# A change to a kernel

A Trainium2 kernel in Tile for eight cores. Each change is traced through the code before it is run; then its result is given, and at the end why.

## The inputs

From the reference program:

~~~python
D_MODEL = 1024
BATCH = 1
SEQ = 1024
DEPTH = 1
GRID_W = 64
CTX_LEN = 256
EPS = 1e-6
F_GROUPS = 4
F_GROUP_DIM = 128
F_WIDTH = F_GROUPS * F_GROUP_DIM
DN_HEADS = 4
DN_DK = 128
DN_DV = 128
DN_WIDTH = DN_HEADS * DN_DV
DN_CONV = 3
DN_CHUNK = 64
MLA_HEADS = 8
MLA_Q_LORA = 384
MLA_KV_LORA = 256
MLA_NOPE = 64
MLA_ROPE = 32
MLA_V = 64
MLA_WIDTH = MLA_HEADS * MLA_V
ROPE_BASE = 10000.0
Q_BLOCK = 128
N_BRANCH = 3
BRANCH_WIDTH = 512
IN_WIDTHS = (F_WIDTH, F_WIDTH,
             DN_HEADS * DN_DK, DN_HEADS * DN_DK, DN_WIDTH, DN_WIDTH, 4 * DN_HEADS,
             MLA_Q_LORA, MLA_KV_LORA, MLA_ROPE, MLA_WIDTH,
             N_BRANCH * D_MODEL)
D_IN = 2 * F_WIDTH + 2 * DN_HEADS * DN_DK + 2 * DN_WIDTH + 4 * DN_HEADS + MLA_Q_LORA + MLA_KV_LORA + MLA_ROPE + MLA_WIDTH + N_BRANCH * D_MODEL
kernel_name = 'hybrid_fourier_deltanet_mla_diffusion_trunk'
_drawn_inputs = setup_float32
def setup_float32(seed: int = 0) -> dict:
    key = jax.random.key(0)
    ks = jax.random.split(key, 24)
    f32 = jnp.float32
    def nrm(k, shape, fan_in):
        return jax.random.normal(k, shape, f32) * (fan_in ** -0.5)
    def gain(k, shape):
        return 1.0 + 0.02 * jax.random.normal(k, shape, f32)
    dt = jnp.exp(jax.random.uniform(ks[10], (DEPTH, 2, DN_HEADS), f32, math.log(1e-3), math.log(1e-1)))
    dn_dt_bias = dt + jnp.log(-jnp.expm1(-dt))
    dn_a_log = jnp.log(jax.random.uniform(ks[11], (DEPTH, 2, DN_HEADS), f32, 1.0, 16.0))
    return {
        'x': jax.random.normal(ks[0], (BATCH, SEQ, D_MODEL), f32),
        'c': jax.random.normal(ks[1], (BATCH, D_MODEL), f32),
        'ctx': jax.random.normal(ks[2], (BATCH, CTX_LEN, D_MODEL), f32),
        'c_ctx': jax.random.normal(ks[3], (D_MODEL,), f32),
        'w_mod': nrm(ks[4], (DEPTH, D_MODEL, 3 * D_MODEL), D_MODEL),
        'b_mod': 0.02 * jax.random.normal(ks[5], (DEPTH, 3 * D_MODEL), f32),
        'g_pre': gain(ks[6], (DEPTH, D_MODEL)),
        'g_post': gain(ks[7], (DEPTH, D_MODEL)),
        'w_in': nrm(ks[8], (DEPTH, D_MODEL, D_IN), D_MODEL),
        'f_w': nrm(ks[9], (DEPTH, F_GROUPS, F_GROUP_DIM, F_GROUP_DIM), F_GROUP_DIM),
        'dn_conv': nrm(ks[12], (DEPTH, DN_CONV, 2 * DN_HEADS * DN_DK + DN_WIDTH), DN_CONV),
        'dn_a_log': dn_a_log,
        'dn_dt_bias': dn_dt_bias,
        'dn_norm': gain(ks[13], (DEPTH, DN_DV)),
        'mla_q_norm': gain(ks[14], (DEPTH, MLA_Q_LORA)),
        'mla_w_uq': nrm(ks[15], (DEPTH, MLA_Q_LORA, MLA_HEADS * (MLA_NOPE + MLA_ROPE)), MLA_Q_LORA),
        'mla_kv_norm': gain(ks[16], (DEPTH, MLA_KV_LORA)),
        'mla_w_ukv': nrm(ks[17], (DEPTH, MLA_KV_LORA, MLA_HEADS * (MLA_NOPE + MLA_V)), MLA_KV_LORA),
        'w_branch': nrm(ks[18], (DEPTH, N_BRANCH, BRANCH_WIDTH, D_MODEL), BRANCH_WIDTH),
        'w_out': nrm(ks[19], (DEPTH, D_MODEL, D_MODEL), D_MODEL),
    }
def setup_float32(seed=0):
    import zlib
    import numpy as np
    out = dict(_drawn_inputs(seed))
    spreads = {}
    factors = {'g_pre': 3.803, 'g_post': 5.822, 'dn_norm': 7.34, 'mla_q_norm': 8.0, 'mla_kv_norm': 8.0}
    for name, (base, spread) in spreads.items():
        noise = np.random.default_rng([zlib.crc32(name.encode()), seed]).standard_normal(out[name].shape)
        drawn = base * np.exp(spread * noise) if base else spread * noise
        out[name] = jnp.asarray(drawn.astype(out[name].dtype))
    for name, factor in factors.items():
        out[name] = (out[name] * factor).astype(out[name].dtype)
    return out
def setup_inputs():
    return {k: jnp.asarray(v).astype(jnp.bfloat16) for k, v in setup_float32(0).items()}
~~~

## The kernel

This version passes the check below. Parts that the changes do not touch are left out, as marked.

~~~python
import numpy as np
import ml_dtypes
import concourse.bass as bass
from concourse import mybir
from concourse.libnrt import PhysicalAddress, TRN2_NUM_CORES_PER_NODE
from concourse.replica_groups import get_dma_mask_from_physical, logical_to_physical_core_id
BF = mybir.dt.bfloat16
F32 = mybir.dt.float32
HF = mybir.dt.float16
ACT = mybir.ActivationFunctionType
ALU = mybir.AluOpType
AX = mybir.AxisListType
MESH = ("core_a", "core_b", "hbm")
GROUPS = [list(range(8))]
O_FAX, O_FAZ, O_Q, O_DZ, O_AB, O_CQ, O_MZ, O_GATE = 0, 512, 1024, 2560, 3072, 3088, 3760, 4272
LEVELS = (1, 2, 4, 8, 16, 32, 64)
def input_shard_spec():
    return {"w_mod": (None, None, MESH), "b_mod": (None, MESH)}
def _tables():
    bf = ml_dtypes.bfloat16
    i = np.arange(128)
    eye = np.eye(128, dtype=np.float32)
# ... lines 23 to 43 left out
    row, col = np.repeat(np.arange(16), 64), np.tile(np.arange(64), 16)
# ... lines 45 to 47 left out
    kt = np.zeros((8, 128, 70), np.float32)
# ... lines 49 to 54 left out
        kt[r, r, 68] = 1.0
# ... lines 56 to 58 left out
DBG = None
def kernel(tc, ins, outs):
    nc = tc.nc
    dbg = DBG or (lambda *a: None)
# ... lines 63 to 75 left out
    with es:
        sb = es.enter_context(tc.sbuf_pool(name="sb", bufs=1))
        wk = es.enter_context(tc.sbuf_pool(name="wk", bufs=2))
        psp = es.enter_context(tc.psum_pool(name="psp", bufs=1))
        def ps(tag, dt=F32):
            return psp.tile([128, 512 if dt == F32 else 1024], dt, name="ps_" + tag, tag=tag, bufs=NB[tag])
        NST = 2
        NB = {"g": 4, "m": 2, "f": 2}
        V, S, G, T, SY = nc.vector, nc.scalar, nc.gpsimd, nc.tensor, nc.sync
        def mm(o, l, r, st, sp):
            return T.matmul(o, l, r, start=st, stop=sp)
        bmd = sb.tile([128, 3], BF, name="bmd")
        cc = sb.tile([128, 2, 8], BF, name="cc")
        SY.dma_start(out=cc[:, 0, :], in_=ins["c"][0].rearrange("(p k) -> p k", p=128))
        SY.dma_start(out=cc[:, 1, :], in_=ins["c_ctx"][:].rearrange("(p k) -> p k", p=128))
        wmod = sb.tile([128, 8, 384], BF, name="wmod", tag="wmsg")
        SY.dma_start(out=wmod[:], in_=ins["w_mod"][0].rearrange("(p k) n -> p k n", p=128))
        SY.dma_start(out=bmd[:], in_=ins["b_mod"][0].rearrange("(a p) -> p a", p=128))
        xo = sb.tile([128, 1024], BF, name="xo")
        SY.dma_start(out=xo[:], in_=x[0, bass.ds(pid * 128, 128), :])
        cb = sb.tile([128, 12 * 128], BF, name="cb")
        SY.dma_start(out=cb[:], in_=d_cbf[bass.ds(dr, 1), :, :].squeeze(0))
        vec = sb.tile([61, 128], BF, name="vec")
# ... lines 99 to 105 left out
        co = sb.tile([36, 1024], BF, name="co")
        spid = S.partition_id()
        for i, (src, a, m, n) in enumerate(((x, 1023, 128, 1024), (x, 128, 128, 1024), (ctx, 255, 32, 256), (ctx, 32, 32, 256))):
            q = (0, 1, 2, 35)[i]
            S.dma_start(out=co[q:q + 1, :], in_=src[0, bass.ds((spid * m + a) % n, 1), :])
        S.dma_start(out=co[3:35, :], in_=ctx[0, bass.ds(spid * 32, 32), :])
        kt = sb.tile([128, 70], F32, name="kt")
        SY.dma_start(out=kt[:], in_=d_kt[bass.ds(pid, 1), :, :].squeeze(0))
        ident = cb[:, 0:128]
        maskY = [cb[:, (1 + l) * 128:(2 + l) * 128] for l in range(7)]
        negN, negT = cb[:, 8 * 128:9 * 128], cb[:, 9 * 128:10 * 128]
        cd, sd = cb[:, 10 * 128:11 * 128], cb[:, 11 * 128:12 * 128]
        ones = sb.tile([128, 128], BF, name="ones")
        V.memset(ones[:], 1.0)
        ones128 = sb.tile([128, 128], BF, name="ones128")
        V.memset(ones128[:], 128.0)
        mhalf = sb.tile([128, 8], F32, name="mhalf")
        V.memset(mhalf[:], -0.5)
        def rsq(o, i, eps):
            V.tensor_scalar(out=o, in0=i, scalar1=eps, scalar2=None, op0=ALU.add)
            G.tensor_tensor(out=o, in0=o, in1=mhalf[:, 0:o.shape[-1]], op=ALU.pow)
        sc_c = sb.tile([128, 8, 2], BF, name="sc_c")
# ... lines 128 to 132 left out
        mod_me = sb.tile([128, 3, 2], F32, name="mod_me")
        V.tensor_tensor(out=mod_me[:], in0=pm[:, 0:6].rearrange("p (a b) -> p a b", b=2),
                        in1=bmd[:].unsqueeze(2).to_broadcast([128, 3, 2]), op=ALU.add)
        ss = sb.tile([128, 2], F32, name="ss")
        V.memset(ss[:, 1:2], 1.0)
        junk = sb.tile([128, 2, 1024], BF, name="junk", tag="plyo")
        S.activation(junk[:, 0, :], xo[:], ACT.Square, accum_out=ss[:, 0:1], scale=1.0 / 32)
        V.tensor_tensor_reduce(out=junk[0:36, 1, :], in0=co[:], in1=co[:], scale=1.0 / 1024, scalar=0.0,
                               op0=ALU.mult, op1=ALU.add, accum_out=ss[0:36, 1:2])
        rr = sb.tile([128, 2], F32, name="rr")
        mod = sb.tile([128, 8, 6], F32, name="mod")
# ... lines 144 to 148 left out
        dgo = sb.tile([128, 2, 128], HF, name="dgo")
# ... lines 150 to 153 left out
        vt = sb.tile([128, 61], F32, name="vt")
        V.tensor_copy(out=vt[:], in_=pv[:, 0:61])
        w_mla = sb.tile([128, 8, 688], BF, name="w_mla", tag="wmo")
        wqkv = sb.tile([128, 8, 1536], BF, name="wqkv", tag="wqpp")
# ... lines 158 to 165 left out
        cf = sb.tile([128, 384], F32, name="cf")
        SY.dma_start(out=cf[:], in_=d_cf[bass.ds(dr, 1), :, :].squeeze(0))
        alg = sb.tile([128, 1], BF, name="alg")
        dtb = sb.tile([128, 1], BF, name="dtb")
        SY.dma_start(out=alg[:], in_=ins["dn_a_log"][0].flatten()[bass.ds(pid, 1)].partition_broadcast(128))
        SY.dma_start(out=dtb[:], in_=ins["dn_dt_bias"][0].flatten()[bass.ds(pid, 1)].partition_broadcast(128))
        triA, triS, onesF = cf[:, 0:128], cf[:, 128:256], cf[:, 256:384]
        wuq = sb.tile([128, 3, 96], BF, name="wuq")
        SY.dma_start(out=wuq[:], in_=ins["mla_w_uq"][0][:, bass.ds(pid * 96, 96)].rearrange("(k p) c -> p k c", p=128))
        wukv = sb.tile([128, 2, 128], BF, name="wukv")
# ... lines 176 to 178 left out
        am = sb.tile([128, 8, 2], F32, name="am")
        V.scalar_tensor_tensor(out=am[:], in0=modv[:, 8:16, :], scalar=1.0,
                               in1=vt[:, 0:8].unsqueeze(2).to_broadcast([128, 8, 2]), op0=ALU.add, op1=ALU.mult)
        bm = modv[:, 0:8, :]
        ggp = sb.tile([128, 8], F32, name="ggp")
        V.tensor_tensor(out=ggp[:], in0=modv[:, 16:24, 0], in1=vt[:, 8:16], op=ALU.mult)
        hTo = sb.tile([128, 8, 164], HF, name="hTo")
        def affine(i, o, src, k, t):
            if i % 2 == 0:
                S.activation(o, src, ACT.Identity, bias=bm[:, k, t:t + 1], scale=am[:, k, t:t + 1])
            else:
                V.tensor_scalar(out=o, in0=src, scalar1=am[:, k, t:t + 1], scalar2=bm[:, k, t:t + 1], op0=ALU.mult, op1=ALU.add)
# ... lines 191 to 214 left out
        sm = sb.tile([128, 3], F32, name="sm")
        V.memset(sm[:], 1.0)
        junk_m = sb.tile([128, 384], BF, name="junk_m")
# ... lines 218 to 221 left out
        lat = sb.tile([128, 6, 128], HF, name="lat")
        lac = sb.tile([32, 3, 128], HF, name="lac")
# ... lines 224 to 226 left out
        V.tensor_scalar(out=lat[:, 3:5, :].rearrange("p a b -> p (a b)"), in0=pk[:, 0:256], scalar1=sm[:, 1:2], scalar2=None, op0=ALU.mult)
        V.tensor_scalar(out=lac[:, 0:2, :].rearrange("p a b -> p (a b)"), in0=pc[0:32, 0:256], scalar1=sm[0:32, 2:3], scalar2=None, op0=ALU.mult)
        V.tensor_copy(out=lac[:, 2, 64:96], in_=pc[0:32, 256:288])
        V.tensor_copy(out=lac[:, 2, 0:16], in_=pc[0:32, 288:304])
        V.tensor_copy(out=lat[:, 5, 0:16], in_=pq[:, 0:16])
        kpe = sb.tile([128, 3, 32], F32, name="kpe")
        V.tensor_copy(out=kpe[:, 0, :], in_=pk[:, 256:288])
# ... lines 234 to 237 left out
        V.tensor_tensor(out=kpe[:, 1, :], in0=kpe[:, 0, :], in1=kt[:, 0:32], op=ALU.mult)
        V.tensor_tensor(out=lat[:, 5, 64:96], in0=kpe[:, 1, :], in1=kpe[:, 2, :], op=ALU.add)
        identh = sb.tile([128, 128], HF, name="identh")
        V.tensor_copy(out=identh[:], in_=ident)
# ... lines 242 to 246 left out
        lat_me = sb.tile([128, 864], HF, name="lat_me")
        V.tensor_copy(out=lat_me[:], in_=ptr[:, 0:864])
        identd = sb.tile([128, 128], BF, name="identd")
        V.tensor_copy(out=identd[:, 0:1], in_=hTo[:, 7, 163:164])
        V.tensor_copy(out=identd[:], in_=ident)
        dcv = sb.tile([128, 36, 128], BF, name="dcv", tag="dckr")
# ... lines 253 to 257 left out
        pre = sb.tile([128, 12, 164], BF, name="pre", tag="plyo")
# ... lines 259 to 268 left out
        qkv_me = sb.tile([128, 8, 486], BF, name="qkv_me", tag="gw")
# ... lines 270 to 276 left out
        wst0 = [sb.tile([128, 8, 512], BF, name="wst", tag="wst", bufs=NST) for _ in range(2)]
        V.tensor_copy(out=wst0[0][:, 0, 0:1], in_=lat_me[:, 0:1])
        V.tensor_copy(out=wst0[1][:, 0, 0:1], in_=qkv_me[:, 7, 0:1])
        w_fax = sb.tile([128, 8, 512], BF, name="w_fax", tag="fax")
        V.tensor_copy(out=w_fax[:, 0, 0:1], in_=qkv_me[:, 7, 0:1])
        qtab = sb.tile([96, 2048], HF, name="qtab")
        SY.dma_start(out=qtab[64:96, :], in_=d_qt[:, :])
        fw = sb.tile([128, 4, 128], BF, name="fw")
        dft = sb.tile([128, 8, 256], BF, name="dft")
        wst = list(wst0) + [None] * 7
        w_cols = (O_FAZ, O_DZ, O_MZ) + tuple(O_GATE + j * 512 for j in range(6))
        def load_gate(j):
            if wst[j] is None:
                wst[j] = sb.tile([128, 8, 512], BF, name="wst", tag="wst", bufs=NST)
            SY.dma_start(out=wst[j][:], in_=w_in[0, :, w_cols[j]:w_cols[j] + 512].rearrange("(k p) c -> p k c", p=128))
            if j == 1:
                SY.dma_start(out=w_fax[:], in_=w_in[0, :, 0:512].rearrange("(k p) c -> p k c", p=128))
            if j == 3:
                SY.dma_start(out=fw[:], in_=ins["f_w"][0].rearrange("g c d -> c g d"))
                SY.dma_start(out=dft[:].rearrange("p t c -> p (t c)"), in_=d_dft[bass.ds(pid, 1), :, :].squeeze(0))
        load_gate(0)
        load_gate(1)
        lat_all = sb.tile([128, 8, 864], HF, name="lat_all", tag="late")
        qkv_all = sb.tile([128, 8, 486], BF, name="qkv_all", tag="qall")
        with tc.collective(replica_groups=GROUPS, shared_outs=[lat_all[:], qkv_all[:]], sems=2) as c_:
            i0 = c_.remote_dma_broadcast_einops(lat_all[:], lat_me[:], remote_sem=c_.sems[0], repeat="R p f -> S p R f")
            i1 = c_.remote_dma_broadcast_einops(qkv_all[:], qkv_me[:], remote_sem=c_.sems[1], rearrange="R p S c -> S p R c")
            c_.wait_inc(c_.sems[0], i0, acquire=[lat_all[:]])
            c_.wait_inc(c_.sems[1], i1, acquire=[qkv_all[:]])
        dbg("lat_all", lat_all[:])
        def gather(o, i, pat, kind="repeat"):
            with tc.collective(replica_groups=GROUPS, shared_outs=[o], sems=1) as c:
                (r,) = c.sems
                inc_ = c.remote_dma_broadcast_einops(o, i, remote_sem=r, **{kind: pat})
                c.wait_inc(r, inc_, acquire=[o])
        CH = ((0, 1), (2, 3, 4, 5), (6, 7, 8, 9))
        vdr = V.partition_id() // 4
# ... lines 314 to 316 left out
        zs = sb.tile([128, 12, 128], BF, name="zs")
        sg = sb.tile([128, 24, 128], BF, name="sg", tag="wmsg")
        fill_q = []
        def gate_unit(st, j, c):
# ... lines 321 to 328 left out
            if j < 3:
                tz = sb.tile([128, 4, 128], BF, name="tz", bufs=2)
# ... lines 331 to 337 left out
        def fax_unit(st, h):
            if h == 0:
                st["p"] = ps("f")
            for k in range(4 * h, 4 * h + 4):
                mm(st["p"][:], hTo[:, k, 1:129], w_fax[:, k, :], k == 0, k == 7)
            if h == 0:
                return
            fax_me = sb.tile([128, 512], BF, name="fax_me", tag="faxme")
            S.copy(fax_me[:], st["p"][:])
            shared["fax"] = fax_all = sb.tile([128, 8, 512], BF, name="fax_all", tag="fax")
            gather(fax_all[:], fax_me[:], "R p f -> S p R f")
        def queue_gate(j):
            st = {}
            for c in range(4):
                fill_q.append(lambda c=c: gate_unit(st, j, c))
        def queue_fax():
            st = {}
            for h in range(2):
                fill_q.append(lambda h=h: fax_unit(st, h))
        def fill(n):
            for _ in range(n):
                if fill_q:
                    fill_q.pop(0)()
# ... lines 361 to 365 left out
        wuqb, wukvb = wuq, wukv
        wuq = sb.tile([128, 3, 96], HF, name="wuqh")
        wukv = sb.tile([128, 2, 128], HF, name="wukvh")
# ... lines 369 to 372 left out
        wrot = sb.tile([128, 3, 2, 2, 8], HF, name="wrot")
# ... lines 374 to 377 left out
        qT = sb.tile([97, 1024], HF, name="qT")
        kT = sb.tile([97, 1280], HF, name="kT")
        vx = sb.tile([128, 10, 65], BF, name="vx")
        G.memset(kT[96:97, :], 64.0)
        V.memset(vx[:, :, 64:65], 1.0)
        for hf in range(2):
# ... lines 384 to 396 left out
            rt = wk.tile([96, 512], HF, name="rt", bufs=1)
# ... lines 398 to 402 left out
        S.copy(kT[0:64, 1024:1280], p[0:64, 0:256])
        G.tensor_copy(out=kT[64:96, 0:1024].rearrange("p (r c) -> p r c", r=8), in_=lat_all[64:96, :, 640:768])
        G.tensor_copy(out=kT[64:96, 1024:1280].rearrange("p (r c) -> p r c", r=8), in_=lat_all[64:96, :, 832:864])
        ctl = sb.tile([128, 2, 256], HF, name="ctl", tag="faxme")
        for k in range(2):
            G.tensor_copy(out=ctl[:, k, :].rearrange("p (r c) -> p r c", r=8), in_=lat_all[:, :, 768 + k * 32:800 + k * 32])
        abc = sb.tile([16, 256], HF, name="abc")
        V.tensor_copy(out=abc[:].rearrange("p (r c) -> p r c", r=8), in_=lat_all[0:16, :, 832:864])
        sel = sb.tile([16, 2], HF, name="sel")
        V.tensor_copy(out=sel[:], in_=kt[0:16, 68:70])
        p = ps("g")
        for n in range(10):
            lh = abc[:, n * 128:(n + 1) * 128] if n < 2 else lat_all[0:16, n - 2, 640:768]
            mm(p[:, 2 * n:2 * n + 2], lh, sel[:], True, True)
        gb = sb.tile([128, 10, 2], F32, name="gb")
        gbn = p[:, 0:20].rearrange("p (n c) -> p n c", c=2)
        for n in range(10):
            i = n + vdr * (1 - 2 * n) if n < 2 else n + vdr * (11 - 2 * n)
            V.tensor_copy(out=gb[:, n:n + 1, :], in_=gbn[:, bass.ds(i, 1), :])
        gg = sb.tile([128, 6, 10], F32, name="gg")
        z, g_, beta = gg[:, 0, :], gg[:, 1, :], gg[:, 2, :]
        V.tensor_scalar(out=z, in0=gb[:, :, 0], scalar1=dtb[:], scalar2=None, op0=ALU.add)
        V.scalar_tensor_tensor(out=gg[:, 3, :], in0=z, scalar=-1.0, in1=z, op0=ALU.mult, op1=ALU.max)
        S.activation(gg[:, 3, :], gg[:, 3, :], ACT.Exp, scale=-1.0)
        S.activation(gg[:, 3, :], gg[:, 3, :], ACT.Ln, bias=1.0)
        V.scalar_tensor_tensor(out=g_, in0=z, scalar=0.0, in1=gg[:, 3, :], op0=ALU.max, op1=ALU.add)
        ea = sb.tile([128, 1], F32, name="ea")
        S.activation(ea[:], alg[:], ACT.Exp)
        V.tensor_scalar(out=g_, in0=g_, scalar1=ea[:], scalar2=-1.0, op0=ALU.mult, op1=ALU.mult)
        S.activation(beta, gb[:, :, 1], ACT.Tanh, scale=0.5)
        V.tensor_scalar(out=beta, in0=beta, scalar1=0.5, scalar2=0.5, op0=ALU.mult, op1=ALU.add)
        dbg("gg", gg[:, 0:4, :])
        def values(b0, bn):
            p = ps("g")
            for b in range(bn):
                for k in range(2):
                    lh = lat_all[:, b, 384 + k * 128:512 + k * 128] if b0 == 0 else ctl[:, k, b * 128:(b + 1) * 128]
                    mm(p[:, b * 64:(b + 1) * 64], lh, wukv[:, k, 64:128], k == 0, k == 1)
            S.copy(vx[:, b0:b0 + bn, 0:64], p[:, 0:bn * 64].rearrange("p (b c) -> p b c", c=64))
        values(0, 8)
        values(8, 2)
        nmx = sb.tile([128, 8, 3], F32, name="nmx")
        nm1 = sb.tile([128, 8], BF, name="nm1")
        def row_max(t):
            for e, (a, b) in enumerate(((0, 512), (512, 1024), (1024, 1280))):
                p = ps("m")
                mm(p[:, 0:b - a], qT[0:96, t * 128:(t + 1) * 128], kT[0:96, a:b], True, True)
                V.reduce_max(out=nmx[:, t, e:e + 1], in_=p[:, 0:b - a], axis=AX.X)
        qkv = sb.tile([128, 3, 1280], BF, name="qkv")
        qa4 = qkv_all[:].rearrange("p r (s c) -> p r s c", s=3)
        for n in range(10):
            dst = qkv[:, :, n * 128:(n + 1) * 128]
            if n < 2:
                V.tensor_copy(out=dst.rearrange("p s (r c) -> p r s c", r=4), in_=qa4[:, bass.ds(4 * n + vdr * (4 - 8 * n), 4), :, 130:162])
# ... lines 457 to 460 left out
        rqk = sb.tile([128, 2, 10], F32, name="rqk")
        cf3 = sb.tile([128, 3, 10], F32, name="cf3")
        eg = sb.tile([128, 4, 10], F32, name="eg")
        S32 = sb.tile([128, 128], F32, name="S32")
        V.memset(S32[:], 0.0)
        Sbf = [sb.tile([128, 128], BF, name=f"Sbf{n}") for n in range(11)]
        V.memset(Sbf[0][:], 0.0)
        o_sl = sb.tile([128, 8, 128], BF, name="o_sl")
        nat = sb.tile([128, 3, 10, 128], BF, name="nat", tag="qall")
        Nm, at, Tb = nat[:, 0], nat[:, 1], nat[:, 2]
        Tt = sb.tile([128, 10, 128], BF, name="Tt")
        Yb = sb.tile([128, 10, 128], BF, name="Yb")
        kr = sb.tile([128, 10, 4, 128], BF, name="kr", tag="dckr")
        gw = sb.tile([128, 10, 3, 128], BF, name="gw", tag="gw")
        nWU, nMT = gw[:, :, 0:2, :], gw[:, :, 2, :]
        qe = sb.tile([128, 10, 128], BF, name="qe")
        gA = sb.tile([128, 10, 128], F32, name="gA")
        ex = {}
        def tri_sums():
            p = ps("g")
            mm(p[:, 0:10], triA, g_, True, True)
            mm(p[:, 10:20], triS, g_, True, True)
            mm(p[:, 20:30], onesF, g_, True, True)
            S.activation(eg[:, 0:3, :].rearrange("p a b -> p (a b)"), p[:, 0:30], ACT.Exp)
            for n in range(10):
                S.mul(gA[:, n, :], triA, g_[:, n:n + 1])
        def norms(gi):
            chs = CH[gi]
            w, c0, lo, hi = len(chs) * 128, chs[0] * 128, chs[0], chs[-1] + 1
            p = ps("g")
            sq = sb.tile([128, 2, 512], BF, name="sq", bufs=2)
            S.activation(sq[:, :, 0:w], qkv[:, 0:2, c0:c0 + w], ACT.Square)
            for s in range(2):
                for e, n in enumerate(chs):
                    mm(p[:, s * 10 + n:s * 10 + n + 1], sq[:, s, e * 128:(e + 1) * 128], (ones128, ones)[s][:, 0:1], True, True)
            for s, ep in ((1, 1e-6), (0, 128e-6)):
                V.tensor_scalar(out=rqk[:, s, lo:hi], in0=p[:, s * 10 + lo:s * 10 + hi], scalar1=ep, scalar2=None, op0=ALU.add)
                G.tensor_tensor(out=rqk[:, s, lo:hi], in0=rqk[:, s, lo:hi], in1=mhalf[:, 0:hi - lo], op=ALU.pow)
            V.tensor_tensor(out=cf3[:, 2, lo:hi], in0=rqk[:, 1, lo:hi], in1=beta[:, lo:hi], op=ALU.mult)
            V.tensor_tensor(out=cf3[:, 0, lo:hi], in0=cf3[:, 2, lo:hi], in1=rqk[:, 1, lo:hi], op=ALU.mult)
            V.tensor_tensor(out=cf3[:, 1, lo:hi], in0=cf3[:, 0, lo:hi], in1=eg[:, 0, lo:hi], op=ALU.mult)
        def decays(gi):
            chs = CH[gi]
            nn, w = len(chs), len(chs) * 128
            ex[gi] = sb.tile([128, 2, 4, 128], BF, name="ex", bufs=2)
            for s in range(2):
                p = ps("g")
                for e, n in enumerate(chs):
                    sl = slice(e * 128, (e + 1) * 128)
                    if s == 0:
                        mm(p[:, sl], gA[:, n, :], triS, True, False)
                    else:
                        mm(p[:, sl], triS, gA[:, n, :], True, False)
                    mm(p[:, sl], ident, (negN, negT)[s], False, True)
                S.activation(ex[gi][:, s, 0:nn, :], p[:, 0:w].rearrange("p (n c) -> p n c", c=128), ACT.Exp)
        def products(gi):
            chs = CH[gi]
            nn, w, lo, hi = len(chs), len(chs) * 128, chs[0], chs[-1] + 1
            pN, pT = ps("g"), ps("g")
            for e, n in enumerate(chs):
                sl = slice(e * 128, (e + 1) * 128)
                kc, qc = qkv[:, 1, n * 128:(n + 1) * 128], qkv[:, 0, n * 128:(n + 1) * 128]
                mm(pN[:, sl], kc, kc, True, True)
                mm(pT[:, sl], kc, qc, True, True)
            for e, n in enumerate(chs):
                V.scalar_tensor_tensor(out=Nm[:, n, :], in0=pN[:, e * 128:(e + 1) * 128], scalar=cf3[:, 0, n:n + 1],
                                       in1=ex[gi][:, 0, e, :], op0=ALU.mult, op1=ALU.mult)
            V.tensor_tensor(out=Nm[:, lo:hi, :], in0=Nm[:, lo:hi, :], in1=ident.unsqueeze(1).to_broadcast([128, nn, 128]), op=ALU.add)
            V.tensor_tensor(out=at[:, lo:hi, :], in0=pT[:, 0:w].rearrange("p (n c) -> p n c", c=128), in1=ex[gi][:, 1, 0:nn, :], op=ALU.mult)
        fill(4)
        row_max(0)
        tri_sums()
        fill(2)
        row_max(1)
        norms(0)
        norms(1)
        norms(2)
        decays(0)
        fill(2)
        row_max(2)
        decays(1)
        products(0)
        row_max(3)
        fill(1)
        decays(2)
        products(1)
        row_max(4)
        fill(1)
        products(2)
        row_max(5)
        fill(2)
        row_max(6)
        row_max(7)
        V.tensor_reduce(out=nm1[:], in_=nmx[:], axis=AX.X, op=ALU.max, negate=True)
        pPt = sb.tile([128, 10, 1024], BF, name="pPt", tag="wqpp")
        pP = [pPt[:, n, :] for n in range(10)]
        m_sl = sb.tile([128, 8, 64], BF, name="m_sl")
        rz = sb.tile([128, 8], F32, name="rz")
        m_all = sb.tile([128, 8, 64], BF, name="m_all")
        def max_rows():
            for hf in range(2):
                p = ps("m")
                for t in range(4):
                    mm(p[96:97, t * 128:(t + 1) * 128], nm1[:, hf * 4 + t:hf * 4 + t + 1], ident, True, True)
                S.mul(qT[96:97, hf * 512:(hf + 1) * 512], p[96:97, :], 1.0 / 64)
        def probs(kb, hf):
            p = ps("m")
            mm(p[:], kT[:, kb * 128:(kb + 1) * 128], qT[:, hf * 512:(hf + 1) * 512], True, True)
            S.activation(pP[kb][:, hf * 512:(hf + 1) * 512], p[:], ACT.Exp)
        def attend(hf):
            p = ps("m")
            for t in range(4):
                q0 = (hf * 4 + t) * 128
                for kb in range(10):
                    mm(p[:, t * 65:t * 65 + 65], pP[kb][:, q0:q0 + 128], vx[:, kb, :], kb == 0, kb == 9)
            pv3 = p[:, 0:260].rearrange("p (t c) -> p t c", c=65)
            V.reciprocal(rz[:, hf * 4:hf * 4 + 4], pv3[:, :, 64])
            V.tensor_tensor(out=m_sl[:, hf * 4:hf * 4 + 4, :], in0=pv3[:, :, 0:64],
                            in1=rz[:, hf * 4:hf * 4 + 4].unsqueeze(2).to_broadcast([128, 4, 64]), op=ALU.mult)
            if hf:
                gather(m_all[:], m_sl[:], "R p S c -> S p R c", kind="rearrange")
# ... lines 582 to 584 left out
        def att(n):
            for _ in range(n):
                if att_q:
                    att_q.pop(0)()
        w_out = sb.tile([128, 8, 1024], BF, name="w_out", tag="wmo")
        cT, cB = None, None
        for l in range(7):
            Y = Yb if l else Tt
            for gi, chs in enumerate(CH):
                nn = len(chs)
                w, lo, hi = nn * 128, chs[0], chs[-1] + 1
# ... lines 596 to 602 left out
            for gi, chs in enumerate(CH):
# ... lines 604 to 609 left out
                if l:
                    p = ps("g")
                    for e, n in enumerate(chs):
                        mm(p[:, e * 128:(e + 1) * 128], cB[:, n, :], Y[:, n, :], True, True)
                    S.copy(Tt[:, lo:hi, :], p[:, 0:w].rearrange("p (n c) -> p n c", c=128))
                if l < 6:
                    V.tensor_copy(out=Tb[:, lo:hi, :], in_=pB[:, 0:w].rearrange("p (n c) -> p n c", c=128))
            cT, cB = Tt, Tb
            if l in (1, 2, 3, 4, 5):
                for n in (2 * l - 2, 2 * l - 1):
                    p = ps("g", BF)
                    for s in range(3):
                        T.transpose(p[:, s * 128:(s + 1) * 128], qkv[:, s, n * 128:(n + 1) * 128], ident)
                    S.activation(kr[:, n, 0, :], p[:, 128:256], ACT.Copy, scale=cf3[:, 1, n:n + 1])
                    V.tensor_scalar(out=kr[:, n, 1, :], in0=p[:, 256:384], scalar1=cf3[:, 2, n:n + 1], scalar2=None, op0=ALU.mult)
                    V.tensor_scalar(out=kr[:, n, 2, :], in0=p[:, 128:256], scalar1=eg[:, 1, n:n + 1], scalar2=None, op0=ALU.mult)
                    V.tensor_scalar(out=kr[:, n, 3, :], in0=p[:, 0:128], scalar1=eg[:, 0, n:n + 1], scalar2=-1.0, op0=ALU.mult, op1=ALU.mult)
            att(2)
            fill(1)
            if l == 3:
                V.tensor_copy(out=w_out[:, 0, 0:1], in_=Yb[:, 9, 0:1])
                SY.dma_start(out=w_out[:], in_=ins["w_out"][0].rearrange("(k p) c -> p k c", p=128))
        att(99)
        wball = sb.tile([128, 3, 4, 1024], BF, name="wball", tag="wqpp")
        wbr = [wball[:, b] for b in range(3)]
        def load_branch(b, after):
            V.tensor_copy(out=wbr[b][:, 0, 0:1], in_=after)
            SY.dma_start(out=wbr[b], in_=ins["w_branch"][0, b].rearrange("(k p) c -> p k c", p=128))
        late = sb.tile([128, 8, 864], BF, name="late", tag="late")
        lf = late[:].rearrange("p a b -> p (a b)")
        yT = sb.tile([128, 12, 128], BF, name="yT")
        cfw = sb.tile([128, 2, 4, 128], BF, name="cfw")
        pq_ = lf[:, 5632:6656].rearrange("p (a b) -> p a b", b=256)
        def filter_weights(j):
            p = ps("f")
            mm(p[:], (cd, sd)[j], fw[:].rearrange("p g d -> p (g d)"), True, True)
            S.copy(cfw[:, j, :, :], p[:].rearrange("p (g d) -> p g d", d=128))
        def row_dft(st, gI):
            e = gI % 2
            if e == 0:
                st["p"] = ps("f")
            for t in range(8):
                mm(st["p"][:, e * 256:(e + 1) * 256], shared["fax"][:, t, gI * 128:(gI + 1) * 128], dft[:, t, :], t == 0, t == 7)
            if e:
                V.tensor_copy(out=pq_[:, gI - 1:gI + 1, :], in_=st["p"][:].rearrange("p (e c) -> p e c", c=256))
        def filtered():
            p = ps("f")
            for gI in range(4):
                for j in range(2):
                    mm(p[:, gI * 128:(gI + 1) * 128], cfw[:, j, gI, :], pq_[:, gI, j * 128:(j + 1) * 128], j == 0, j == 1)
            V.tensor_tensor(out=yT[:, 0:4, :], in0=p[:].rearrange("p (g c) -> p g c", c=128), in1=zs[:, 0:4, :], op=ALU.mult)
# ... lines 661 to 663 left out
        def prep(a):
            p = ps("g")
            for e in range(2):
                mm(p[:, e * 256:e * 256 + 256], cT[:, a + e, :], kr[:, a + e, 0:2, :].rearrange("p a c -> p (a c)"), True, True)
            S.copy(nWU[:, a:a + 2, :, :], p[:].rearrange("p (n s c) -> p n s c", n=2, s=2))
# ... lines 669 to 711 left out
        o_all = sb.tile([128, 8, 128], BF, name="o_all")
        dbg("S", Sbf[2][:])
        gather(o_all[:], o_sl[:], "R p S c -> S p R c", kind="rearrange")
        fill(99)
        gbc = lf[:, 0:1024]
        dgg = lf[:, 1024:2048].rearrange("p (a b) -> p a b", b=128)
        ggl = sb.tile([128, 8], F32, name="ggl")
        V.tensor_copy(out=ggl[:, 0:1], in_=S32[:, 0:1])
        V.tensor_copy(out=ggl[:], in_=ggp[:])
# ... lines 721 to 726 left out
        V.tensor_tensor(out=yT[:, 8:12, :], in0=p[:, 0:512].rearrange("p (a b) -> p a b", b=128), in1=zs[:, 8:12, :], op=ALU.mult)
        br = sb.tile([128, 3, 8, 128], BF, name="br", tag="wgbr")
        mg = lf[:, 2048:3072].rearrange("p (a b) -> p a b", b=128)
        def branch(b):
            for h2 in range(2):
                p = ps("f" if b == 0 else "m")
                hs = slice(h2 * 4, h2 * 4 + 4)
                for c in range(4):
                    for k in range(4):
                        a = (h2 * 4 + c) * 128
                        mm(p[:, c * 128:(c + 1) * 128], wbr[b][:, k, a:a + 128], yT[:, b * 4 + k, :], k == 0, k == 3)
                V.scalar_tensor_tensor(out=br[:, b, hs, :], in0=sg[:, b * 8 + h2 * 4:b * 8 + h2 * 4 + 4, :], scalar=1.0,
                                       in1=p[:].rearrange("p (a b) -> p a b", b=128), op0=ALU.add, op1=ALU.mult)
                if b == 2:
                    V.tensor_tensor(out=br[:, 0, hs, :], in0=br[:, 0, hs, :], in1=br[:, 2, hs, :], op=ALU.add)
                elif b == 1:
                    V.tensor_tensor(out=mg[:, hs, :], in0=br[:, 0, hs, :], in1=br[:, 1, hs, :], op=ALU.add)
        branch(0)
        branch(2)
        for hf in range(2):
            p = ps("f")
            mm(p[:], ones[:], dgg[:, hf * 4:hf * 4 + 4, :].rearrange("p a b -> p (a b)"), True, True)
            S.copy(gbc[:, hf * 512:(hf + 1) * 512], p[:])
        os_ = lf[:, 4096:4608].rearrange("p (a b) -> p a b", b=128)
        V.tensor_tensor(out=os_, in0=o_all[:, 0:4, :], in1=o_all[:, 4:8, :], op=ALU.add)
        so = sb.tile([128, 4], F32, name="so")
        for j in range(4):
            if j % 2:
                S.activation(junk_m[:, 0:128], os_[:, j, :], ACT.Square, accum_out=so[:, j:j + 1], scale=128.0 ** -0.5)
            else:
                V.tensor_tensor_reduce(out=junk_m[:, 128:256], in0=os_[:, j, :], in1=os_[:, j, :], scale=1.0 / 128, scalar=0.0,
                                       op0=ALU.mult, op1=ALU.add, accum_out=so[:, j:j + 1])
        rsq(so[:], so[:], 1e-6)
        dso = lf[:, 4608:5120].rearrange("p (a b) -> p a b", b=128)
        V.tensor_tensor(out=dso, in0=ident.unsqueeze(1).to_broadcast([128, 4, 128]), in1=so[:].unsqueeze(2).to_broadcast([128, 4, 128]), op=ALU.mult)
        p = ps("g")
        for j in range(4):
            mm(p[:, j * 128:(j + 1) * 128], os_[:, j, :], dso[:, j, :], True, True)
        V.scalar_tensor_tensor(out=yT[:, 4:8, :], in0=p[:].rearrange("p (a b) -> p a b", b=128), scalar=vt[:, 19:20],
                               in1=zs[:, 4:8, :], op0=ALU.mult, op1=ALU.mult)
        dbg("yT", yT[:])
        branch(1)
        sy = sb.tile([128, 2], F32, name="sy")
        py = [ps("m"), ps("m")]
        for hf in range(2):
            for k in range(8):
                mm(py[hf][:], mg[:, k, :], w_out[:, k, hf * 512:(hf + 1) * 512], k == 0, k == 7)
            S.activation(lf[:, 5120:5632], py[hf][:], ACT.Square, accum_out=sy[:, hf:hf + 1], scale=1.0 / 32)
        ry = sb.tile([128, 1], F32, name="ry")
        V.tensor_tensor(out=ry[:], in0=sy[:, 0:1], in1=sy[:, 1:2], op=ALU.add)
        rsq(ry[:], ry[:], 16e-6)
        yo = sb.tile([128, 1024], F32, name="yo", tag="plyo")
        fin = [lf[:, 3072 + hf * 512:3584 + hf * 512] for hf in range(2)]
        fall = [sb.tile([128, 8, 512], BF, name="fall", tag="wst", bufs=NST) for _ in range(2)]
        for t in fall:
            G.memset(t[:], 0.0)
        for hf in range(2):
            cs = slice(hf * 512, (hf + 1) * 512)
            V.scalar_tensor_tensor(out=yo[:, cs], in0=py[hf][:], scalar=ry[:], in1=gbc[:, cs], op0=ALU.mult, op1=ALU.mult)
            V.tensor_tensor(out=fin[hf], in0=yo[:, cs], in1=xo[:, cs], op=ALU.add)
        with tc.collective(replica_groups=GROUPS, shared_outs=[fall[0][:], fall[1][:]], sems=2) as c_:
            for arm in tc.SwitchCoreId([mybir.EngineType.Pool], n=TRN2_NUM_CORES_PER_NODE):
                me = arm.logical % 8
# ... lines 790 to 794 left out
                if me == 0:
                    n = sum(get_dma_mask_from_physical(logical_to_physical_core_id(arm.logical + r), root).bit_count() for r in range(8))
                    for hf in range(2):
                        c_.wait_inc(c_.sems[hf], n, acquire=[fall[hf][:]])
        for hf in range(2):
            (SY, S)[hf].dma_start(out=out[0][:, hf * 512:(hf + 1) * 512].rearrange("(r p) f -> p r f", p=128), in_=fall[hf][:])
~~~

## The check

Each version is built for the chip and then run in the instruction-level simulator with its race detector on. The run must end, and the outputs must be finite and agree with the reference within bounds. A version can fail by a data race, a semaphore race, a deadlock, NaN or inf, wrong values, a read of memory that it has not written, or a refusal by the build. The simulator fills memory that was never written with NaN and refuses most reads of bytes that still belong to an earlier tile. Tile gives a tile its slot at its first write; tiles of one tag take their slots in the order in which the code first writes them, while other ready work may be reordered; a deadlock over slots is found when the kernel is built.

## Change 1, to the kernel above

~~~diff
--- before.py
+++ after.py
@@ -363,6 +363,32 @@
         queue_fax()
         for j in range(2, 9):
             queue_gate(j)
+        abc = sb.tile([16, 256], HF, name="abc")
+        V.tensor_copy(out=abc[:].rearrange("p (r c) -> p r c", r=8), in_=lat_all[0:16, :, 832:864])
+        sel = sb.tile([16, 2], HF, name="sel")
+        V.tensor_copy(out=sel[:], in_=kt[0:16, 68:70])
+        p = ps("g")
+        for n in range(10):
+            lh = abc[:, n * 128:(n + 1) * 128] if n < 2 else lat_all[0:16, n - 2, 640:768]
+            mm(p[:, 2 * n:2 * n + 2], lh, sel[:], True, True)
+        gb = sb.tile([128, 10, 2], F32, name="gb")
+        gbn = p[:, 0:20].rearrange("p (n c) -> p n c", c=2)
+        for n in range(10):
+            i = n + vdr * (1 - 2 * n) if n < 2 else n + vdr * (11 - 2 * n)
+            V.tensor_copy(out=gb[:, n:n + 1, :], in_=gbn[:, bass.ds(i, 1), :])
+        gg = sb.tile([128, 6, 10], F32, name="gg")
+        z, g_, beta = gg[:, 0, :], gg[:, 1, :], gg[:, 2, :]
+        V.tensor_scalar(out=z, in0=gb[:, :, 0], scalar1=dtb[:], scalar2=None, op0=ALU.add)
+        V.scalar_tensor_tensor(out=gg[:, 3, :], in0=z, scalar=-1.0, in1=z, op0=ALU.mult, op1=ALU.max)
+        S.activation(gg[:, 3, :], gg[:, 3, :], ACT.Exp, scale=-1.0)
+        S.activation(gg[:, 3, :], gg[:, 3, :], ACT.Ln, bias=1.0)
+        V.scalar_tensor_tensor(out=g_, in0=z, scalar=0.0, in1=gg[:, 3, :], op0=ALU.max, op1=ALU.add)
+        ea = sb.tile([128, 1], F32, name="ea")
+        S.activation(ea[:], alg[:], ACT.Exp)
+        V.tensor_scalar(out=g_, in0=g_, scalar1=ea[:], scalar2=-1.0, op0=ALU.mult, op1=ALU.mult)
+        S.activation(beta, gb[:, :, 1], ACT.Tanh, scale=0.5)
+        V.tensor_scalar(out=beta, in0=beta, scalar1=0.5, scalar2=0.5, op0=ALU.mult, op1=ALU.add)
+        dbg("gg", gg[:, 0:4, :])
         wuqb, wukvb = wuq, wukv
         wuq = sb.tile([128, 3, 96], HF, name="wuqh")
         wukv = sb.tile([128, 2, 128], HF, name="wukvh")
@@ -406,32 +432,6 @@
         ctl = sb.tile([128, 2, 256], HF, name="ctl", tag="faxme")
         for k in range(2):
             G.tensor_copy(out=ctl[:, k, :].rearrange("p (r c) -> p r c", r=8), in_=lat_all[:, :, 768 + k * 32:800 + k * 32])
-        abc = sb.tile([16, 256], HF, name="abc")
-        V.tensor_copy(out=abc[:].rearrange("p (r c) -> p r c", r=8), in_=lat_all[0:16, :, 832:864])
-        sel = sb.tile([16, 2], HF, name="sel")
-        V.tensor_copy(out=sel[:], in_=kt[0:16, 68:70])
-        p = ps("g")
-        for n in range(10):
-            lh = abc[:, n * 128:(n + 1) * 128] if n < 2 else lat_all[0:16, n - 2, 640:768]
-            mm(p[:, 2 * n:2 * n + 2], lh, sel[:], True, True)
-        gb = sb.tile([128, 10, 2], F32, name="gb")
-        gbn = p[:, 0:20].rearrange("p (n c) -> p n c", c=2)
-        for n in range(10):
-            i = n + vdr * (1 - 2 * n) if n < 2 else n + vdr * (11 - 2 * n)
-            V.tensor_copy(out=gb[:, n:n + 1, :], in_=gbn[:, bass.ds(i, 1), :])
-        gg = sb.tile([128, 6, 10], F32, name="gg")
-        z, g_, beta = gg[:, 0, :], gg[:, 1, :], gg[:, 2, :]
-        V.tensor_scalar(out=z, in0=gb[:, :, 0], scalar1=dtb[:], scalar2=None, op0=ALU.add)
-        V.scalar_tensor_tensor(out=gg[:, 3, :], in0=z, scalar=-1.0, in1=z, op0=ALU.mult, op1=ALU.max)
-        S.activation(gg[:, 3, :], gg[:, 3, :], ACT.Exp, scale=-1.0)
-        S.activation(gg[:, 3, :], gg[:, 3, :], ACT.Ln, bias=1.0)
-        V.scalar_tensor_tensor(out=g_, in0=z, scalar=0.0, in1=gg[:, 3, :], op0=ALU.max, op1=ALU.add)
-        ea = sb.tile([128, 1], F32, name="ea")
-        S.activation(ea[:], alg[:], ACT.Exp)
-        V.tensor_scalar(out=g_, in0=g_, scalar1=ea[:], scalar2=-1.0, op0=ALU.mult, op1=ALU.mult)
-        S.activation(beta, gb[:, :, 1], ACT.Tanh, scale=0.5)
-        V.tensor_scalar(out=beta, in0=beta, scalar1=0.5, scalar2=0.5, op0=ALU.mult, op1=ALU.add)
-        dbg("gg", gg[:, 0:4, :])
         def values(b0, bn):
             p = ps("g")
             for b in range(bn):
@@ -443,11 +443,11 @@
         values(8, 2)
         nmx = sb.tile([128, 8, 3], F32, name="nmx")
         nm1 = sb.tile([128, 8], BF, name="nm1")
-        def row_max(t):
-            for e, (a, b) in enumerate(((0, 512), (512, 1024), (1024, 1280))):
-                p = ps("m")
-                mm(p[:, 0:b - a], qT[0:96, t * 128:(t + 1) * 128], kT[0:96, a:b], True, True)
-                V.reduce_max(out=nmx[:, t, e:e + 1], in_=p[:, 0:b - a], axis=AX.X)
+        def row_max(t, e):
+            a, b = ((0, 512), (512, 1024), (1024, 1280))[e]
+            p = ps("m")
+            mm(p[:, 0:b - a], qT[0:96, t * 128:(t + 1) * 128], kT[0:96, a:b], True, True)
+            V.reduce_max(out=nmx[:, t, e:e + 1], in_=p[:, 0:b - a], axis=AX.X)
         qkv = sb.tile([128, 3, 1280], BF, name="qkv")
         qa4 = qkv_all[:].rearrange("p r (s c) -> p r s c", s=3)
         for n in range(10):
@@ -499,20 +499,20 @@
             V.tensor_tensor(out=cf3[:, 2, lo:hi], in0=rqk[:, 1, lo:hi], in1=beta[:, lo:hi], op=ALU.mult)
             V.tensor_tensor(out=cf3[:, 0, lo:hi], in0=cf3[:, 2, lo:hi], in1=rqk[:, 1, lo:hi], op=ALU.mult)
             V.tensor_tensor(out=cf3[:, 1, lo:hi], in0=cf3[:, 0, lo:hi], in1=eg[:, 0, lo:hi], op=ALU.mult)
-        def decays(gi):
+        def decays(gi, s):
             chs = CH[gi]
             nn, w = len(chs), len(chs) * 128
-            ex[gi] = sb.tile([128, 2, 4, 128], BF, name="ex", bufs=2)
-            for s in range(2):
-                p = ps("g")
-                for e, n in enumerate(chs):
-                    sl = slice(e * 128, (e + 1) * 128)
-                    if s == 0:
-                        mm(p[:, sl], gA[:, n, :], triS, True, False)
-                    else:
-                        mm(p[:, sl], triS, gA[:, n, :], True, False)
-                    mm(p[:, sl], ident, (negN, negT)[s], False, True)
-                S.activation(ex[gi][:, s, 0:nn, :], p[:, 0:w].rearrange("p (n c) -> p n c", c=128), ACT.Exp)
+            if s == 0:
+                ex[gi] = sb.tile([128, 2, 4, 128], BF, name="ex", bufs=2)
+            p = ps("g")
+            for e, n in enumerate(chs):
+                sl = slice(e * 128, (e + 1) * 128)
+                if s == 0:
+                    mm(p[:, sl], gA[:, n, :], triS, True, False)
+                else:
+                    mm(p[:, sl], triS, gA[:, n, :], True, False)
+                mm(p[:, sl], ident, (negN, negT)[s], False, True)
+            S.activation(ex[gi][:, s, 0:nn, :], p[:, 0:w].rearrange("p (n c) -> p n c", c=128), ACT.Exp)
         def products(gi):
             chs = CH[gi]
             nn, w, lo, hi = len(chs), len(chs) * 128, chs[0], chs[-1] + 1
@@ -527,30 +527,17 @@
                                        in1=ex[gi][:, 0, e, :], op0=ALU.mult, op1=ALU.mult)
             V.tensor_tensor(out=Nm[:, lo:hi, :], in0=Nm[:, lo:hi, :], in1=ident.unsqueeze(1).to_broadcast([128, nn, 128]), op=ALU.add)
             V.tensor_tensor(out=at[:, lo:hi, :], in0=pT[:, 0:w].rearrange("p (n c) -> p n c", c=128), in1=ex[gi][:, 1, 0:nn, :], op=ALU.mult)
-        fill(4)
-        row_max(0)
-        tri_sums()
-        fill(2)
-        row_max(1)
-        norms(0)
-        norms(1)
-        norms(2)
-        decays(0)
-        fill(2)
-        row_max(2)
-        decays(1)
-        products(0)
-        row_max(3)
-        fill(1)
-        decays(2)
-        products(1)
-        row_max(4)
-        fill(1)
-        products(2)
-        row_max(5)
-        fill(2)
-        row_max(6)
-        row_max(7)
+        rm_q = [lambda t=t, e=e: row_max(t, e) for t in range(8) for e in range(3)]
+        F1 = lambda: fill(1)
+        order = [F1, F1, F1, F1, tri_sums, lambda: norms(0), lambda: norms(1), F1, lambda: decays(0, 0), lambda: decays(0, 1), lambda: norms(2), F1,
+                 lambda: products(0), lambda: decays(1, 0), F1, lambda: decays(1, 1), F1, lambda: products(1), F1,
+                 lambda: decays(2, 0), F1, lambda: decays(2, 1), F1, lambda: products(2), F1, F1]
+        for i, f in enumerate(order):
+            f()
+            if rm_q:
+                rm_q.pop(0)()
+        while rm_q:
+            rm_q.pop(0)()
         V.tensor_reduce(out=nm1[:], in_=nmx[:], axis=AX.X, op=ALU.max, negate=True)
         pPt = sb.tile([128, 10, 1024], BF, name="pPt", tag="wqpp")
         pP = [pPt[:, n, :] for n in range(10)]
@@ -586,6 +573,10 @@
             for _ in range(n):
                 if att_q:
                     att_q.pop(0)()
+        krs = sb.tile([128, 10, 4], F32, name="krs")
+        for i, src in enumerate((cf3[:, 1, :], cf3[:, 2, :], eg[:, 1, :])):
+            G.tensor_copy(out=krs[:, :, i], in_=src)
+        G.tensor_scalar(out=krs[:, :, 3], in0=eg[:, 0, :], scalar1=-1.0, scalar2=None, op0=ALU.mult)
         w_out = sb.tile([128, 8, 1024], BF, name="w_out", tag="wmo")
         cT, cB = None, None
         for l in range(7):
@@ -613,17 +604,15 @@
                         mm(p[:, e * 128:(e + 1) * 128], cB[:, n, :], Y[:, n, :], True, True)
                     S.copy(Tt[:, lo:hi, :], p[:, 0:w].rearrange("p (n c) -> p n c", c=128))
                 if l < 6:
-                    V.tensor_copy(out=Tb[:, lo:hi, :], in_=pB[:, 0:w].rearrange("p (n c) -> p n c", c=128))
+                    (S.copy if gi == 0 else V.tensor_copy)(out=Tb[:, lo:hi, :], in_=pB[:, 0:w].rearrange("p (n c) -> p n c", c=128))
             cT, cB = Tt, Tb
             if l in (1, 2, 3, 4, 5):
                 for n in (2 * l - 2, 2 * l - 1):
                     p = ps("g", BF)
-                    for s in range(3):
-                        T.transpose(p[:, s * 128:(s + 1) * 128], qkv[:, s, n * 128:(n + 1) * 128], ident)
-                    S.activation(kr[:, n, 0, :], p[:, 128:256], ACT.Copy, scale=cf3[:, 1, n:n + 1])
-                    V.tensor_scalar(out=kr[:, n, 1, :], in0=p[:, 256:384], scalar1=cf3[:, 2, n:n + 1], scalar2=None, op0=ALU.mult)
-                    V.tensor_scalar(out=kr[:, n, 2, :], in0=p[:, 128:256], scalar1=eg[:, 1, n:n + 1], scalar2=None, op0=ALU.mult)
-                    V.tensor_scalar(out=kr[:, n, 3, :], in0=p[:, 0:128], scalar1=eg[:, 0, n:n + 1], scalar2=-1.0, op0=ALU.mult, op1=ALU.mult)
+                    for i, s in enumerate((1, 2, 1, 0)):
+                        T.transpose(p[:, i * 128:(i + 1) * 128], qkv[:, s, n * 128:(n + 1) * 128], ident)
+                    V.tensor_tensor(out=kr[:, n, :, :], in0=p[:, 0:512].rearrange("p (s c) -> p s c", s=4),
+                                    in1=krs[:, n, :].unsqueeze(2).to_broadcast([128, 4, 128]), op=ALU.mult)
             att(2)
             fill(1)
             if l == 3:
@@ -713,6 +702,10 @@
         dbg("S", Sbf[2][:])
         gather(o_all[:], o_sl[:], "R p S c -> S p R c", kind="rearrange")
         fill(99)
+        fall = [sb.tile([128, 8, 512], BF, name="fall", tag="wst", bufs=NST) for _ in range(2)]
+        G.memset(fall[1][:], 0.0)
+        for h in range(2):
+            V.memset(fall[0][:, 4 * h:4 * h + 4, :], 0.0)
         gbc = lf[:, 0:1024]
         dgg = lf[:, 1024:2048].rearrange("p (a b) -> p a b", b=128)
         ggl = sb.tile([128, 8], F32, name="ggl")
@@ -741,12 +734,6 @@
                     V.tensor_tensor(out=br[:, 0, hs, :], in0=br[:, 0, hs, :], in1=br[:, 2, hs, :], op=ALU.add)
                 elif b == 1:
                     V.tensor_tensor(out=mg[:, hs, :], in0=br[:, 0, hs, :], in1=br[:, 1, hs, :], op=ALU.add)
-        branch(0)
-        branch(2)
-        for hf in range(2):
-            p = ps("f")
-            mm(p[:], ones[:], dgg[:, hf * 4:hf * 4 + 4, :].rearrange("p a b -> p (a b)"), True, True)
-            S.copy(gbc[:, hf * 512:(hf + 1) * 512], p[:])
         os_ = lf[:, 4096:4608].rearrange("p (a b) -> p a b", b=128)
         V.tensor_tensor(out=os_, in0=o_all[:, 0:4, :], in1=o_all[:, 4:8, :], op=ALU.add)
         so = sb.tile([128, 4], F32, name="so")
@@ -759,6 +746,12 @@
         rsq(so[:], so[:], 1e-6)
         dso = lf[:, 4608:5120].rearrange("p (a b) -> p a b", b=128)
         V.tensor_tensor(out=dso, in0=ident.unsqueeze(1).to_broadcast([128, 4, 128]), in1=so[:].unsqueeze(2).to_broadcast([128, 4, 128]), op=ALU.mult)
+        branch(0)
+        branch(2)
+        for hf in range(2):
+            p = ps("f")
+            mm(p[:], ones[:], dgg[:, hf * 4:hf * 4 + 4, :].rearrange("p a b -> p (a b)"), True, True)
+            S.copy(gbc[:, hf * 512:(hf + 1) * 512], p[:])
         p = ps("g")
         for j in range(4):
             mm(p[:, j * 128:(j + 1) * 128], os_[:, j, :], dso[:, j, :], True, True)
@@ -768,22 +761,22 @@
         branch(1)
         sy = sb.tile([128, 2], F32, name="sy")
         py = [ps("m"), ps("m")]
-        for hf in range(2):
-            for k in range(8):
-                mm(py[hf][:], mg[:, k, :], w_out[:, k, hf * 512:(hf + 1) * 512], k == 0, k == 7)
-            S.activation(lf[:, 5120:5632], py[hf][:], ACT.Square, accum_out=sy[:, hf:hf + 1], scale=1.0 / 32)
+        for kk in range(2):
+            for hf in range(2):
+                for k in range(4 * kk, 4 * kk + 4):
+                    mm(py[hf][:], mg[:, k, :], w_out[:, k, hf * 512:(hf + 1) * 512], k == 0, k == 7)
+        S.activation(lf[:, 5120:5632], py[0][:], ACT.Square, accum_out=sy[:, 0:1], scale=1.0 / 32)
+        S.activation(lf[:, 5120:5632], py[1][:], ACT.Square, accum_out=sy[:, 1:2], scale=1.0 / 32)
         ry = sb.tile([128, 1], F32, name="ry")
         V.tensor_tensor(out=ry[:], in0=sy[:, 0:1], in1=sy[:, 1:2], op=ALU.add)
         rsq(ry[:], ry[:], 16e-6)
-        yo = sb.tile([128, 1024], F32, name="yo", tag="plyo")
+        yo = sb.tile([128, 1024], BF, name="yo", tag="plyo")
         fin = [lf[:, 3072 + hf * 512:3584 + hf * 512] for hf in range(2)]
-        fall = [sb.tile([128, 8, 512], BF, name="fall", tag="wst", bufs=NST) for _ in range(2)]
-        for t in fall:
-            G.memset(t[:], 0.0)
-        for hf in range(2):
-            cs = slice(hf * 512, (hf + 1) * 512)
-            V.scalar_tensor_tensor(out=yo[:, cs], in0=py[hf][:], scalar=ry[:], in1=gbc[:, cs], op0=ALU.mult, op1=ALU.mult)
-            V.tensor_tensor(out=fin[hf], in0=yo[:, cs], in1=xo[:, cs], op=ALU.add)
+        V.scalar_tensor_tensor(out=yo[:, 0:512], in0=py[0][:], scalar=ry[:], in1=gbc[:, 0:512], op0=ALU.mult, op1=ALU.mult)
+        S.activation(yo[:, 512:1024], py[1][:], ACT.Copy, scale=ry[:])
+        V.tensor_tensor(out=fin[0], in0=yo[:, 0:512], in1=xo[:, 0:512], op=ALU.add)
+        V.tensor_tensor(out=yo[:, 512:1024], in0=yo[:, 512:1024], in1=gbc[:, 512:1024], op=ALU.mult)
+        V.tensor_tensor(out=fin[1], in0=yo[:, 512:1024], in1=xo[:, 512:1024], op=ALU.add)
         with tc.collective(replica_groups=GROUPS, shared_outs=[fall[0][:], fall[1][:]], sems=2) as c_:
             for arm in tc.SwitchCoreId([mybir.EngineType.Pool], n=TRN2_NUM_CORES_PER_NODE):
                 me = arm.logical % 8
~~~

### Trace

1. The hunks in order.
- abc, sel, gb, gg and ea move from after `ctl` to before `wuqb, wukvb = wuq, wukv`; one tile of PSUM tag "g" moves with them.
- `row_max(t)` becomes `row_max(t, e)`: one "m" bank and one column of nmx per call.
- `decays(gi)` becomes `decays(gi, s)`; tile ex (two slots) is made at s == 0.
- The straight call list becomes `order`, interleaved with rm_q.
- New tile krs [128, 10, 4] F32 is written on G.
- The Tb copy for gi == 0 moves from V to S.
- kr: four transposes and one V product replace three transposes and four scalings.
- fall (tag "wst") is made and zeroed after `fill(99)`, by G and V.
- branch(0), branch(2) and gbc move below dso.
- The py matmuls interleave over two banks; yo becomes BF; its second half goes through S.

2. Moved gates. The block reads lat_all, kt, vdr, dtb and alg. lat_all has `c_.wait_inc(c_.sems[0], i0, acquire=[lat_all[:]])` above; `vdr = V.partition_id() // 4` stands above; kt, dtb and alg are loaded long before. None is the renamed wuq or wukv. Could the earlier `p` leak into `S.copy(kT[0:64, 1024:1280], p[0:64, 0:256])`? At that point the old code had no gate p either, so p comes from the left-out projection lines in both versions. gb is filled at n = 0..9, with i = 0 or 1 for n < 2 and 2..9 after that, so all ten columns are written before z and beta read them. Nothing printed between redefines g_ or beta; the left-out lines there do not show.

3. rm_q. It holds 8 * 3 = 24 lambdas with t and e bound as defaults. `order` has 26 entries, so trip 0 pops (0,0), trip 12 pops (4,0), trip 23 pops (7,2) and trips 24 and 25 pop none. All 24 nmx cells precede `V.tensor_reduce(out=nm1[:]`. Each call writes one whole group with start and stop in its own "m" tile, and the two slots recycle after the reduce_max.

4. Order of the chunk work. Is eg or cf3 read before it is written? tri_sums is entry 4, norms(0) entry 5, norms(1) entry 6, decays(0,0) and (0,1) entries 8 and 9, norms(2) entry 10, products(0) entry 12. products(1) comes after both decays(1,·), and products(2) after both decays(2,·) and norms(2). gA comes from tri_sums. ex[2] is the third ex tile and needs ex[0]'s slot; products(0), the last reader of ex[0], is earlier in code. No slot cycle.

5. Accumulation in decays. Each column block does start=True and then its closing matmul before the next block's start. The Trainium skill's PSUM page says a first_mm clears the bits of the whole bank but not the data; the earlier blocks are already complete, so their values stand.

6. Fill count. The old list filled 4+2+2+1+1+2 = 12; the new one has F1 13 times: four first, then entries 7, 11, 14, 16, 18, 20, 22, 24, 25. One more unit runs early. Does that break ctl and fax_me on tag "faxme"? If the queue starts with gates 0 and 1 and then fax (those lines are partly left out), fax_me is written at the tenth fill, entry 20, after `values(8, 2)` has read ctl. `fill` pops in list order and stops when empty, so the remaining units are not skipped: `fill(99)` empties the queue. gate_unit is left out.

7. krs. Column 0 is cf3[:,1], column 1 cf3[:,2], column 2 eg[:,1], column 3 eg[:,0] times -1. All sources are SBUF, which G may read, and norms(0..2) cover columns 0..9 of cf3. The transposes (1, 2, 1, 0) give k, v, k, q. The old kr rows were k*cf3[1], v*cf3[2], k*eg[1], -q*eg[0]: equal row by row. n runs 0,1 at l=1, 4,5 at l=3 and 8,9 at l=5. The BF tile is 1024*2 = 2048 bytes, one bank; four blocks use 1024 bytes. Each transpose has unit step and even length, the form that the PSUM page calls right. The V product has one PSUM input and one SBUF input. Growth is 160 bytes per partition.

8. Tb on S. Is S.copy given names it takes? The call is `S.copy(out=..., in_=...)`; the printed calls are positional, so the names rest on the builder, unseen. Data: pB is PSUM, which S reads. Tb[0:2] is rewritten after this chunk's `mm(... cB[:, n, :], Y[:, n, :] ...)` reads it, and Tile tracks that dependence across engines.

9. fall. Its two slots are those of the last two wst tiles, read by gate units; `fill(99)` stands before the memsets, so the readers are already traced and the release can come. Code order of first writes is fall[1], then fall[0]; every core traces the same order, so addresses match across cores. fall[0] is zeroed in rows 0..3 and 4..7, all eight; fall[1] whole. The final collective lists both as shared_outs after the memsets, and nothing printed takes tag "wst" in between.

10. The branch move. os_ is lf 4096..4608, dso 4608..5120, gbc 0..1024, dgg 1024..2048, mg 2048..3072, scratch 5120..5632, fin 3072..4096: disjoint. Does a later p go wrong? `p = ps("g")` follows the gbc loop. branch(1) still follows branch(0), so br[:, 0], with branch 2 added, is complete before mg. In code order V now waits on o_all before branch(0)'s products; the gather's sends are issued already, so none of them waits on that.

11. py. hf 0 takes k 0..3, hf 1 k 0..3, then hf 0 k 4..7, hf 1 k 4..7. Two open groups in one bank would lose bits, as the PSUM page warns, but `py = [ps("m"), ps("m")]` gives two tiles, and two live PSUM tiles do not share a bank. start is at k == 0 only. sy columns 0 and 1 are both written before ry.

12. Tail. First half: py*ry*gbc in one V op. Second half: `ACT.Copy, scale=ry[:]`, then times gbc, then plus xo: the same product. A [128,1] pointer scale is legal on ScalarE. yo as BF adds roundings of a part in a few hundred before a sum that was already stored in BF; small beside that store. The plyo tag shrinks for this tile, and junk needs 4096 bytes anyway.

13. Forecast. No fault followed from a printed line. The riskiest new access is the early memset of fall into the wst slots, closed by `fill(99)` above it and by Tile's slot release; next is the krs pairing, closed by the row match in step 7. Remaining doubt: the keyword names of S.copy, the left-out gate_unit, and the extra BF rounding. A pass is expected.

Verdict before the run: it passes the check (chance of passing: 84 in 100).

### Result

The version passed the check.

## Why change 1 passed

A near version read memory that it had not written, or went out of bounds:

~~~text
concourse.bass_interp.WorkerFailure: Worker process crashed during simulation: 5 (exit code 1), 6 (exit code 1), 7 (exit code 1), 8 (exit code 1)
Worker 5 raised RuntimeError: Attempt to read data for sbuf tensor fall_2220 (id: 130) accessed memory that's potentially conflicting with
- wst_1722 (line 290, id: 117)
(The other workers' errors are in this exception's `raised`, and on stderr.)
~~~

From that version to this one:

~~~diff
--- before.py
+++ after.py
@@ -703,4 +703,8 @@
         gather(o_all[:], o_sl[:], "R p S c -> S p R c", kind="rearrange")
         fill(99)
+        fall = [sb.tile([128, 8, 512], BF, name="fall", tag="wst", bufs=NST) for _ in range(2)]
+        G.memset(fall[1][:], 0.0)
+        for h in range(2):
+            V.memset(fall[0][:, 4 * h:4 * h + 4, :], 0.0)
         gbc = lf[:, 0:1024]
         dgg = lf[:, 1024:2048].rearrange("p (a b) -> p a b", b=128)
@@ -769,5 +773,4 @@
         yo = sb.tile([128, 1024], BF, name="yo", tag="plyo")
         fin = [lf[:, 3072 + hf * 512:3584 + hf * 512] for hf in range(2)]
-        fall = [sb.tile([128, 8, 512], BF, name="fall", tag="wst", bufs=NST) for _ in range(2)]
         V.scalar_tensor_tensor(out=yo[:, 0:512], in0=py[0][:], scalar=ry[:], in1=gbc[:, 0:512], op0=ALU.mult, op1=ALU.mult)
         S.activation(yo[:, 512:1024], py[1][:], ACT.Copy, scale=ry[:])
~~~

The riskiest edit is `fall`, which now takes the two "wst" slots right after `fill(99)`. The last line, `dma_start(... in_=fall[hf][:])`, stands outside the arms, so every core reads both tiles. Yet only `me == 0` announces `c_.wait_inc(c_.sems[hf], n, acquire=[fall[hf][:]])`. The printed lines show no arrival on the other cores; lines 790 to 794 are left out. There the local write must come from `G.memset(fall[1][:], 0.0)` and the two `V.memset(fall[0][:, 4 * h:4 * h + 4, :], 0.0)`, h = 0 and 1, covering rows 0..3 and 4..7.

The rule comes from the check: Tile gives a slot at the first write, and most reads of bytes that still belong to an earlier tile are refused. The near version makes the same tiles but has none of these memsets. Its message names a read of `fall_2220` conflicting with `wst_1722`, with workers 5 to 8 crashed. The reading instruction is not named; likely it is the final DMA on cores where nothing had written `fall`.

The passing kernel before the change had `for t in fall: G.memset(t[:], 0.0)` at the later place. The change moves that write forward, after the queued gate units, before the collective.

On a chip. No chip run of this version is shown, and a pass in the simulator leaves that open.

The trace in hindsight. The forecast was right. Step 9 decided it: it found all eight rows of `fall[0]` and the whole of `fall[1]` written after `fill(99)` and before the collective. It treated the memsets as a slot-release question and did not say that they are the only printed write on cores other than `me == 0`, which the last DMA reads; the near run shows that the memsets are needed, though not which instruction made the read. One clause of step 12 is false: it calls the BF roundings of `yo` small beside the BF store of the sum, but each is a rounding of the same relative size, and the second half of `yo` takes two of them; only the check's bounds show that they are tolerable. The pass settles, for the simulator, the keyword names in step 8 and the BF rounding in step 12. Step 6 rested on the partly left-out queue order and `gate_unit`, step 9 on `gate_unit`; the last collective's lines 790 to 794 are left out too.

To carry over. When a zero fill of a tile that shares a pool tag is moved or dropped, check on each core that receives no arrival for it that a local write still precedes the first read of that tile.
